# Encoder layer: two gated FFNs, windowed and dilated attention, gated embedding

A Trainium2 kernel in Tile, and a series of changes to it. Each change is traced through the code, then its result is given.

The kernel carries 256 tokens of width 2048 through a gated FFN, an attention mixer, a second gated FFN and a gated per-layer embedding. Every fp32 operand of a projection is split by Scalar and Vector into a high and a low fp32r part, and TensorE sums three matmuls per block in one PSUM bank; `pair_product` computes gate and up together with seven instead of eight half-size products over the first four row blocks. Weights stream on the Sync queue through three `raw` slots, two more in each FFN pool, and six `wh` and `wl` slots, while the residual stream `h` stays in SBUF. Transposes of finished activations are deferred in `later` and emitted inside the next product, and the generator `residual` starts inside the last product of its stage. Each tag has a fixed number of slots, and a tile takes its slot at its first write, after the readers of the tile that held it before.

## The inputs

The reference program's inputs, by name, type and shape:

~~~text
x: float32 [1, 256, 2048]
p: float32 [1, 1, 256, 256]
ffn1_pre_g: float32 [1, 2048]
ffn1_w_gate: float32 [1, 2048, 5632]
ffn1_w_up: float32 [1, 2048, 5632]
ffn1_w_down: float32 [1, 5632, 2048]
ffn1_post_g: float32 [1, 2048]
mix_pre_g: float32 [1, 2048]
w_qkv: float32 [1, 2048, 6144]
na_rpb: float32 [1, 4, 15, 31]
out_g: float32 [1, 2048]
w_o: float32 [1, 2048, 2048]
mix_post_g: float32 [1, 2048]
ffn2_pre_g: float32 [1, 2048]
ffn2_w_gate: float32 [1, 2048, 5632]
ffn2_w_up: float32 [1, 2048, 5632]
ffn2_w_down: float32 [1, 5632, 2048]
ffn2_post_g: float32 [1, 2048]
ple_pre_g: float32 [1, 2048]
w_ple_gate: float32 [1, 2048, 2048]
w_ple_proj: float32 [1, 256, 2048]
ple_post_g: float32 [1, 2048]
~~~

## The kernel

This version passes the check below.

~~~python
from contextlib import ExitStack
import concourse.bass as bass
import concourse.tile as tile
from concourse import mybir
from concourse.masks import make_identity
from concourse._compat import with_exitstack
F32 = mybir.dt.float32
F32R = mybir.dt.float32r
AF = mybir.ActivationFunctionType
ALU = mybir.AluOpType
AX = mybir.AxisListType
PSUM = bass.MemoryType.PSUM
P = 128
D = 2048
S = 256
NT = S // P
DFF = 5632
PLE = 256
HD = 128
GW = 64
NB = 512
KB = NB // P
EPS = 1e-6
FF_GROUPS = (3, 3, 3, 2)
SUPER = 8
MID = 3
BIG = 3.0e38
@with_exitstack
def encoder_layer(ctx: ExitStack, tc: tile.TileContext, a: dict, out: bass.AP):
    nc = tc.nc
    const = ctx.enter_context(tc.tile_pool(name="const", bufs=1))
    resid = ctx.enter_context(tc.tile_pool(name="resid", bufs=1))
    acts = ctx.enter_context(tc.tile_pool(name="acts", bufs=1))
    wpool = ctx.enter_context(tc.tile_pool(name="wpool", bufs=3))
    gpool = ctx.enter_context(tc.tile_pool(name="gpool", bufs=2))
    work = ctx.enter_context(tc.tile_pool(name="work", bufs=2))
    small = ctx.enter_context(tc.tile_pool(name="small", bufs=4))
    ps_acc = ctx.enter_context(tc.tile_pool(name="ps_acc", bufs=4, space=PSUM))
    ps_tr = ctx.enter_context(tc.tile_pool(name="ps_tr", bufs=2, space=PSUM))
    ps_o = ctx.enter_context(tc.tile_pool(name="ps_o", bufs=2, space=PSUM))
    ident = const.tile([P, P], F32, name="ident")
    make_identity(nc, ident)
    mhalf = const.tile([P, 16], F32, name="mhalf")
    nc.gpsimd.memset(mhalf, -0.5)
    def load_rows(w, r0, n, c0, pool=wpool, bufs=3):
        raw = pool.tile([P, 4, NB], F32, name="raw", bufs=bufs)
        rows_ = w[r0 : r0 + n * P, c0 : c0 + NB]
        raw_loads.append(nc.sync.dma_start(raw[:, :n], rows_.rearrange("(k p) n -> p k n", p=P)))
        return raw
    def split(raw):
        n = raw.shape[1]
        wh = wpool.tile([P, 2, NB], F32R, name="wh", bufs=6)
        wl = wpool.tile([P, 2, NB], F32R, name="wl", bufs=6)
        nc.scalar.copy(wh[:, :n], raw)
        nc.vector.tensor_tensor(wl[:, :n], raw, wh[:, :n].bitcast(F32), op=ALU.subtract)
        return [(wh[:, i], wl[:, i]) for i in range(n)]
    def load_parts(w, r0, nk, c0):
        parts = []
        for k0 in range(0, nk, 4):
            n = min(4, nk - k0)
            raw = load_rows(w, r0 + k0 * P, n, c0)
            for j in range(0, n, 2):
                parts += split(raw[:, j : min(j + 2, n)])
        return parts
    def mac(acc, xs, parts, first=False, last=False):
        for i, ((xh, xl), (wh, wl)) in enumerate(zip(xs, parts)):
            lead, tail = first and i == 0, last and i == len(parts) - 1
            nc.tensor.matmul(acc, xh, wh, start=lead, stop=False)
            nc.tensor.matmul(acc, xl, wh, start=False, stop=False)
            nc.tensor.matmul(acc, xh, wl, start=False, stop=tail)
    def of_tile(lhs, t):
        tok = slice(t * P, (t + 1) * P)
        return [(hi[:, tok], lo[:, tok]) for hi, lo in lhs]
    later, raw_loads, ffn_pool = [], [], [None]
    def product(
        acc, lhs, w, r0, c0, first=True, last=True, steps=None, ahead=None, mid=None, jobs=True
    ):
        nk = len(lhs)
        s0 = 0
        for n in steps or [nk % SUPER] * (nk % SUPER > 0) + [SUPER] * (nk // SUPER):
            if ahead is not None:
                ahead(s0)
            parts = load_parts(w, r0 + s0 * P, n, c0)
            for t in range(NT):
                xs = of_tile(lhs[s0 : s0 + n], t)
                lead, tail = first and s0 == 0, last and s0 + n == nk
                cut = n - MID if mid is not None and t == NT - 1 and s0 + n == nk else 0
                if cut > 0:
                    mac(acc[t], xs[:cut], parts[:cut], first=lead)
                    lead = False
                if mid is not None and t == NT - 1 and s0 + n == nk:
                    mid()
                cut = max(cut, 0)
                mac(acc[t], xs[cut:], parts[cut:], first=lead, last=tail)
            s0 += n
            if jobs:
                run_later()
    def run_later():
        for job in later:
            job()
        later.clear()
    def pair_product(lhs, sums, wa, ca, wb, cb):
        a11, a12 = of_tile(lhs[:2], 0), of_tile(lhs[2:4], 0)
        a22 = of_tile(lhs[2:4], 1)
        s1, s2, s3, s4 = sums
        nk = len(lhs)
        def bank(x):
            if x == "s":
                return ps_o.tile([P, NB], F32, name="pair_s", tag="o")
            return ps_acc.tile([P, NB], F32, name=f"pair_{x}", tag="acc")
        def part(name):
            return ffn_pool[0].tile([P, NB], F32, name=name, tag="part", bufs=6)
        def add(out_, x, y):
            nc.vector.tensor_tensor(out_, x, y, op=ALU.add)
        def rest(w, k, c, accs_, first=False, last=False):
            parts = load_parts(w, k * P, 4, c)
            for t, acc in accs_:
                mac(acc, of_tile(lhs[k : k + 4], t), parts, first=first, last=last)
        ra = load_rows(wa, 0, 4, ca, pool=ffn_pool[0], bufs=2)
        rb = load_rows(wb, 0, 4, cb, pool=ffn_pool[0], bufs=2)
        x = bank("s")
        mac(x, a11, split(ra[:, :2]), first=True, last=True)
        p1 = part("p1")
        nc.scalar.copy(p1, x)
        add(ra[:, :2], ra[:, :2], rb[:, :2])
        x = bank("s")
        mac(x, s1, split(ra[:, :2]), first=True, last=True)
        r5 = part("r5")
        nc.scalar.copy(r5, x)
        v, z = bank("v"), bank("z")
        rest(wb, 4, cb, [(1, v), (0, z)], first=True)
        run_later()
        add(ra[:, :2], ra[:, :2], rb[:, 2:])
        x = bank("s")
        mac(x, s2, split(ra[:, :2]), first=True, last=True)
        w_ = part("w")
        add(w_, x, p1)
        mac(z, s4, split(rb[:, 2:]))
        add(rb[:, 2:], rb[:, :2], rb[:, 2:])
        rest(wb, 8, cb, [(1, v), (0, z)])
        x = bank("s")
        mac(x, s3, split(rb[:, 2:]), first=True, last=True)
        v_ = part("v")
        add(v_, x, w_)
        nc.vector.tensor_tensor(w_, r5, w_, op=ALU.subtract)
        nc.vector.tensor_tensor(r5, r5, v_, op=ALU.subtract)
        y, x = bank("y"), bank("x")
        mac(y, a12, split(ra[:, 2:]), first=True)
        add(ra[:, :2], ra[:, :2], ra[:, 2:])
        rest(wb, 12, cb, [(1, v), (0, z)], last=True)
        add(r5, v, r5)
        add(w_, z, w_)
        mac(x, a22, split(ra[:, :2]), first=True)
        for k in (4, 8, 12):
            rest(wa, k, ca, [(0, y), (1, x)], last=k == 12)
        assert nk == 16
        add(p1, y, p1)
        add(v_, x, v_)
        return (p1, v_), (w_, r5)
    def accs(name):
        return [ps_acc.tile([P, NB], F32, name=f"{name}{t}", tag="acc") for t in range(NT)]
    def gain(g, c0, name):
        t = gpool.tile([P, NB], F32, name=name, tag="gain")
        nc.sync.dma_start(t, bass.AP(tensor=g.tensor, offset=g.offset + c0, ap=[[0, P], [1, NB]]))
        return t
    def rsqrt_mean(v, n, scale):
        m = small.tile([P, 1], F32, name="m")
        r = small.tile([P, 1], F32, name="r", bufs=30)
        c = scale * scale
        nc.vector.tensor_reduce(m, v, axis=AX.X, op=ALU.add)
        nc.gpsimd.tensor_scalar(m, m, c / n, c * EPS, op0=ALU.mult, op1=ALU.add)
        nc.gpsimd.tensor_tensor(r, m, mhalf[:, :1], op=ALU.pow)
        return r
    def squares(x, acc_col):
        sq = work.tile([P, NB], F32, name="sq", tag="sq")
        nc.scalar.activation(sq, x, AF.Square, accum_out=acc_col)
    def transposed_split(x, hi, lo, t, g=None, tag="sq"):
        tr = ps_tr.tile([P, KB, P], F32, name="tr", tag="tr")
        for k in range(KB):
            nc.tensor.transpose(tr[:, k], x[:, k * P : (k + 1) * P], ident)
        tok = slice(t * P, (t + 1) * P)
        if g is not None:
            y = work.tile([P, KB, P], F32, name="y_g", tag=tag)
            nc.vector.tensor_tensor(y, tr, g.unsqueeze(2).broadcast_to([P, KB, P]), op=ALU.mult)
            tr = y
        nc.scalar.copy(hi[:, :, tok], tr)
        nc.vector.tensor_tensor(lo[:, :, tok], tr, hi[:, :, tok].bitcast(F32), op=ALU.subtract)
        return tr
    def token_sums(a11, a12, a21, a22):
        hi, lo = (
            acts.tile([P, 2, 2, 2, P], F32R, name=f"sums_{x}", tag=f"sums_{x}") for x in "hl"
        )
        y = [work.tile([P, 2, 2, P], F32, name="y_s", tag="sq") for _ in range(2)]
        nc.vector.tensor_tensor(y[0][:, 0], a21, a22, op=ALU.subtract)
        nc.vector.tensor_tensor(y[0][:, 1], y[0][:, 0], a11, op=ALU.subtract)
        nc.vector.tensor_tensor(y[1][:, 0], a11, a21, op=ALU.subtract)
        nc.vector.tensor_tensor(y[1][:, 1], a12, y[0][:, 1], op=ALU.add)
        for i in range(2):
            nc.scalar.copy(hi[:, i], y[i])
            nc.vector.tensor_tensor(lo[:, i], y[i], hi[:, i].bitcast(F32), op=ALU.subtract)
        return [
            [(hi[:, i, j, k], lo[:, i, j, k]) for k in range(2)] for i in range(2) for j in range(2)
        ]
    def new_split(pool, name, bufs):
        hi = pool.tile([P, KB, S], F32R, name=f"{name}_h", tag=f"{name}_h", bufs=bufs)
        lo = pool.tile([P, KB, S], F32R, name=f"{name}_l", tag=f"{name}_l", bufs=bufs)
        return hi, lo
    def rows(blocks):
        return [(hi[:, k], lo[:, k]) for hi, lo in blocks for k in range(KB)]
    h = resid.tile([P, NT, D], F32, name="h")
    row_g = const.tile([P, 5, D // P], F32, name="row_g")
    nc.sync.dma_start(row_g, a["row_gT"].rearrange("p (i k) -> p i k", i=5))
    xT = a["xT"].rearrange("(k p) s -> p k s", p=P)
    x_blocks = [new_split(acts, "u", D // NB) for _ in range(D // NB)]
    x_first = []
    def load_x(k):
        if k % 2:
            return
        hi, lo = (u[:, k % KB : k % KB + 2] for u in x_blocks[k // KB])
        xb = work.tile([P, 2, S], F32, name="xb", tag="y0" if k < KB else "hg")
        nc.sync.dma_start(xb, xT[:, k : k + 2])
        for i in range(2):
            g = row_g[:, 0, k + i : k + i + 1]
            nc.scalar.activation(hi[:, i], xb[:, i], AF.Copy, scale=g)
            nc.vector.scalar_tensor_tensor(
                lo[:, i], xb[:, i], g, hi[:, i].bitcast(F32), op0=ALU.mult, op1=ALU.subtract
            )
        if k < KB:
            x_first.append(xb)
    def load_h(k):
        t = k // KB - NT
        if t < 0:
            return
        with tc.issue_after(raw_loads[-1].ins):
            nc.sync.dma_start(h[:, t], a["x"][t * P : (t + 1) * P])
    def prenorm_factor(t):
        ss = small.tile([P, D // NB], F32, name="ssh")
        for b in range(D // NB):
            squares(h[:, t, b * NB : (b + 1) * NB], ss[:, b : b + 1])
        return rsqrt_mean(ss, D, 1.0)
    def residual(fg, ssf, scale, blocks, rs, g, sums=None):
        blocks += [new_split(acts, "u", D // NB) for _ in range(D // NB)]
        r, y0 = [], []
        for b0 in range(0, D // NB, 2):
            for t in range(NT):
                if b0 == 0:
                    r.append(rsqrt_mean(ssf[t], D, scale))
                for b in range(b0, b0 + 2):
                    cols = slice(b * NB, (b + 1) * NB)
                    nc.vector.scalar_tensor_tensor(
                        h[:, t, cols], fg[:, t, cols], r[t], h[:, t, cols], op0=ALU.mult, op1=ALU.add
                    )
                    y = transposed_split(
                        h[:, t, cols], *blocks[b], t, g[:, b * KB : (b + 1) * KB],
                        tag="y0" if b == 0 else "sq",
                    )
                    if b == 0:
                        y0.append(y)
                yield
        if sums is not None:
            later.append(lambda: sums.extend(token_sums(*(y[:, i : i + 2] for y in y0 for i in (0, 2)))))
        later.append(lambda: rs.extend(prenorm_factor(t) for t in range(NT)))
    def square_sums():
        return [small.tile([P, D // NB], F32, name="ssf") for _ in range(NT)]
    def swiglu(pool, f, ssf, res, blocks, rs, sums, w_gate, w_up, w_down, g_post):
        lhs = rows(blocks)
        ffn_pool[0] = pool
        f0 = 0
        def gated(x, t):
            y = pool.tile([P, NB], F32, name="gs", bufs=3)
            nc.scalar.activation(y, x, AF.Silu, scale=rs[t])
            return y
        for gi, ng in enumerate(FF_GROUPS):
            hid = []
            for nb in range(f0, f0 + ng):
                c0 = nb * NB
                if nb > 0:
                    gate, up = pair_product(lhs, sums, w_gate, c0, w_up, c0)
                    gs = [gated(gate[t], t) for t in range(NT)]
                else:
                    gate, up = accs("gate"), accs("up")
                    if rs is None:
                        steps = [1, 1] + [2] * 7
                        product(gate, lhs, w_gate, 0, c0, steps=steps, ahead=load_x)
                        for i, x in enumerate(x_first):
                            g = row_g[:, 0, 2 * i : 2 * i + 2].unsqueeze(2).broadcast_to([P, 2, S])
                            nc.vector.tensor_tensor(x, x, g, op=ALU.mult)
                        a1, a2 = x_first
                        half = [slice(t * P, (t + 1) * P) for t in range(NT)]
                        sums += token_sums(*(x[:, :, h_] for h_ in half for x in (a1, a2)))
                        product(up, lhs, w_up, 0, c0, steps=[4] * 4, ahead=load_h)
                        rs = [prenorm_factor(t) for t in range(NT)]
                        gs = [gated(gate[t], t) for t in range(NT)]
                    else:
                        product(gate, lhs, w_gate, 0, c0)
                        gs = [gated(gate[t], t) for t in range(NT)]
                        product(up, lhs, w_up, 0, c0)
                split_ = new_split(pool, "hid", 3)
                for t in range(NT):
                    y = up[t] if nb > 0 else pool.tile([P, NB], F32, name="hm", tag="part", bufs=6)
                    nc.vector.scalar_tensor_tensor(y, up[t], rs[t], gs[t], op0=ALU.mult, op1=ALU.mult)
                    later.append(lambda y=y, s_=split_, t=t: transposed_split(y, *s_, t))
                hid.append(split_)
            last = gi == len(FF_GROUPS) - 1
            hrows = rows(hid)
            for b in range(D // NB):
                gp = gain(g_post, b * NB, "g_post") if last else None
                acc = accs("down")
                def down_out(t):
                    f_t = f[:, t, b * NB : (b + 1) * NB]
                    if gi == 0:
                        nc.scalar.copy(f_t, acc[t])
                    else:
                        nc.vector.tensor_tensor(f_t, f_t, acc[t], op=ALU.add)
                    if last:
                        squares(f_t, ssf[t][:, b : b + 1])
                        nc.vector.tensor_tensor(f_t, f_t, gp, op=ALU.mult)
                def mid():
                    down_out(0)
                    if last and b == D // NB - 1:
                        next(res)
                product(acc, hrows, w_down, f0 * NB, b * NB, steps=[KB] * ng if b == 0 else None, mid=mid)
                down_out(1)
            f0 += ng
    with tc.tile_pool(name="ffn1", bufs=2) as pool:
        f = pool.tile([P, NT, D], F32, name="f", bufs=1)
        ssf, u_blocks, u_rs = square_sums(), [], []
        res = residual(f, ssf, 2.0, u_blocks, u_rs, row_g[:, 1])
        swiglu(
            pool, f, ssf, res, x_blocks, None, [],
            a["ffn1_w_gate"], a["ffn1_w_up"], a["ffn1_w_down"], a["ffn1_post_g"],
        )
        list(res)
    rs = u_rs
    mix = ctx.enter_context(ExitStack())
    pool = mix.enter_context(tc.tile_pool(name="mix", bufs=1))
    with ExitStack() as att:
        mconst = att.enter_context(tc.tile_pool(name="mconst", bufs=1))
        attn = att.enter_context(tc.tile_pool(name="attn", bufs=1))
        dil_bias = mconst.tile([P, NT, S], F32, name="dil_bias")
        nc.sync.dma_start(dil_bias, a["dil_bias"].rearrange("(t p) k -> p t k", p=P))
        na_mask = attn.tile([P, NT, S], F32, name="na_mask", tag="y", bufs=2)
        nc.sync.dma_start(na_mask, a["na_mask"].rearrange("(t p) k -> p t k", p=P))
        na_bias = [
            pool.tile([P, KB, S], F32, name="na_bias", tag=f"hid_{x}", bufs=4) for x in "hl"
        ]
        for t in range(NT):
            nc.sync.dma_start(na_bias[t], a["na_bias"][t * P : (t + 1) * P].rearrange("p (h k) -> p h k", h=KB))
            mask = na_mask[:, t].unsqueeze(1).broadcast_to([P, KB, S])
            nc.vector.tensor_tensor(na_bias[t], na_bias[t], mask, op=ALU.add)
        rope = mconst.tile([P, NT, 2, HD], F32, name="rope")
        nc.sync.dma_start(rope, a["rope"].rearrange("(t p) c d -> p t c d", p=P))
        lhs = rows(u_blocks)
        rq = []
        def query_factor():
            for t in range(NT):
                r = small.tile([P, 1], F32, name="rq", bufs=2)
                nc.vector.tensor_scalar(r, rs[t], HD**-0.5, 0.0, op0=ALU.mult, op1=ALU.add)
                rq.append(r)
        later.append(query_factor)
        def heads_transposed(acc, fac, rotate, name):
            hi, lo = (attn.tile([P, KB, S], F32R, name=f"{name}_{x}") for x in "hl")
            def turn(y, t):
                tr = ps_tr.tile([P, KB, P], F32, name="tr", tag="tr")
                for k in range(KB):
                    nc.tensor.transpose(tr[:, k], y[:, k].rearrange("p a d -> p (a d)"), ident)
                tok = slice(t * P, (t + 1) * P)
                nc.scalar.copy(hi[:, :, tok], tr)
                nc.vector.tensor_tensor(lo[:, :, tok], tr, hi[:, :, tok].bitcast(F32), op=ALU.subtract)
            for t in range(NT):
                y = attn.tile([P, KB, 2, HD // 2], F32, name="y", tag="y", bufs=2)
                src = acc[t].rearrange("p (h a d) -> p h a d", a=2, d=HD // 2)
                if rotate:
                    z = work.tile([P, KB, 2, HD // 2], F32, name="z", tag="sq")
                    cos = rope[:, t, 0].unsqueeze(1).broadcast_to([P, KB, HD])
                    nsin = rope[:, t, 1, : HD // 2].unsqueeze(1).broadcast_to([P, KB, HD // 2])
                    sin = rope[:, t, 1, HD // 2 :].unsqueeze(1).broadcast_to([P, KB, HD // 2])
                    nc.vector.scalar_tensor_tensor(
                        y.rearrange("p h a d -> p h (a d)"), acc[t].rearrange("p (h d) -> p h d", d=HD),
                        fac[t], cos, op0=ALU.mult, op1=ALU.mult,
                    )
                    nc.vector.scalar_tensor_tensor(
                        z[:, :, 0], src[:, :, 1], fac[t], nsin, op0=ALU.mult, op1=ALU.mult
                    )
                    nc.vector.scalar_tensor_tensor(
                        z[:, :, 1], src[:, :, 0], fac[t], sin, op0=ALU.mult, op1=ALU.mult
                    )
                    nc.vector.tensor_tensor(y, y, z, op=ALU.add)
                else:
                    nc.scalar.activation(y, src, AF.Copy, scale=fac[t])
                later.append(lambda y=y, t=t: turn(y, t))
            return hi, lo
        def attend(qT, kT, v, bias, o_split, g):
            for t in range(NT):
                tok = slice(t * P, (t + 1) * P)
                o = ps_o.tile([P, KB, HD], F32, name="o", tag="o")
                den = small.tile([P, KB], F32, name="den")
                for h0 in range(0, KB, 2):
                    sc = ps_tr.tile([P, 2, S], F32, name="sc", tag="tr")
                    pr = attn.tile([P, 2, S], F32, name="pr", bufs=2)
                    for j in range(2):
                        hh = h0 + j
                        for i, (x, y) in enumerate(((0, 0), (1, 0), (0, 1))):
                            nc.tensor.matmul(
                                sc[:, j], qT[x][:, hh, tok], kT[y][:, hh], start=i == 0, stop=i == 2
                            )
                    for j in range(2):
                        hh = h0 + j
                        sb = attn.tile([P, S], F32, name="sb", bufs=2)
                        nmax = small.tile([P, 1], F32, name="nmax")
                        nc.vector.tensor_tensor_reduce(
                            sb, sc[:, j], bias(t, hh), -1.0, BIG,
                            op0=ALU.add, op1=ALU.min, accum_out=nmax,
                        )
                        nc.scalar.activation(
                            pr[:, j], sb, AF.Exp, bias=nmax, scale=-1.0, accum_out=den[:, hh : hh + 1]
                        )
                    pt = ps_tr.tile([P, 2, NT, P], F32, name="pt", tag="tr")
                    for j in range(2):
                        for kt in range(NT):
                            nc.tensor.transpose(pt[:, j, kt], pr[:, j, kt * P : (kt + 1) * P], ident)
                    pts = attn.tile([P, 2, NT, P], F32, name="pts", bufs=2)
                    nc.scalar.copy(pts, pt)
                    for j in range(2):
                        hh = h0 + j
                        for kt in range(NT):
                            nc.tensor.matmul(
                                o[:, hh], pts[:, j, kt], v[:, kt, hh * HD : (hh + 1) * HD],
                                start=kt == 0, stop=kt == NT - 1,
                            )
                sq = work.tile([P, KB, HD], F32, name="sq", tag="sq")
                nc.scalar.activation(sq, o, AF.Square)
                ss = small.tile([P, KB], F32, name="sso")
                nc.vector.tensor_reduce(ss, sq, axis=AX.X, op=ALU.add)
                d2 = small.tile([P, KB], F32, name="d2")
                nc.vector.scalar_tensor_tensor(d2, den, HD * EPS, den, op0=ALU.mult, op1=ALU.mult)
                nc.vector.tensor_tensor(ss, ss, d2, op=ALU.add)
                nc.vector.tensor_scalar(ss, ss, 1.0 / HD, 0.0, op0=ALU.mult, op1=ALU.add)
                ro = small.tile([P, KB], F32, name="ro")
                nc.gpsimd.tensor_tensor(ro, ss, mhalf[:, :KB], op=ALU.pow)
                on = work.tile([P, KB, HD], F32, name="on", tag="hg")
                nc.vector.tensor_tensor(
                    on, o, ro.unsqueeze(2).broadcast_to([P, KB, HD]), op=ALU.mult
                )
                on = on.rearrange("p h d -> p (h d)")
                later.append(lambda on=on, t=t: transposed_split(on, *o_split, t, g, tag="y0"))
        w_na, w_dil = 4 * HD, 12 * HD
        o_blocks = []
        for g in range(4):
            if g == 0:
                c = (0, w_na, 2 * w_na)
            else:
                c = tuple(3 * w_na + i * w_dil + (g - 1) * NB for i in range(3))
            acc = accs("q")
            product(acc, lhs, a["w_qkv"], 0, c[0])
            qT = heads_transposed(acc, rq, g > 0, "qT")
            acc = accs("k")
            product(acc, lhs, a["w_qkv"], 0, c[1])
            kT = heads_transposed(acc, rs, g > 0, "kT")
            acc = accs("v")
            product(acc, lhs, a["w_qkv"], 0, c[2])
            v = attn.tile([P, NT, NB], F32, name="v")
            for t in range(NT):
                nc.scalar.activation(v[:, t], acc[t], AF.Copy, scale=rs[t])
            o_split = new_split(pool, "hid", 4)
            if g == 0:
                bias = lambda t, hh: na_bias[t][:, hh]
            else:
                bias = lambda t, hh: dil_bias[:, t]
            attend(qT, kT, v, bias, o_split, row_g[:, 4, g * KB : (g + 1) * KB])
            o_blocks.append(o_split)
    lhs = rows(o_blocks)
    pool2 = mix.enter_context(tc.tile_pool(name="mix_f", bufs=1))
    f = pool2.tile([P, NT, D], F32, name="f")
    ssf, u_blocks, u_sums, rs = square_sums(), [], [], []
    res = residual(f, ssf, 1.0, u_blocks, rs, row_g[:, 2], u_sums)
    early = 12
    def mix_out(b, acc, t, gp):
        squares(acc[t], ssf[t][:, b : b + 1])
        nc.vector.tensor_tensor(f[:, t, b * NB : (b + 1) * NB], acc[t], gp, op=ALU.mult)
    started = []
    for b in range(2):
        acc = accs("mo")
        product(acc, lhs[:early], a["w_o"], 0, b * NB, last=False, jobs=b > 0)
        started.append(acc)
    for b in range(D // NB):
        gp = gain(a["mix_post_g"], b * NB, "g_post")
        acc = started[b] if b < 2 else accs("mo")
        def mid():
            mix_out(b, acc, 0, gp)
            if b == D // NB - 1:
                next(res)
        k0 = early if b < 2 else 0
        product(acc, lhs[k0:], a["w_o"], k0 * P, b * NB, first=k0 == 0, mid=mid)
        mix_out(b, acc, 1, gp)
    list(res)
    mix.close()
    ffn2 = ctx.enter_context(ExitStack())
    f_pool = ffn2.enter_context(tc.tile_pool(name="f2", bufs=1, side="right"))
    p_h = work.tile([P, PLE // P, S], F32R, name="p_h", tag="hg")
    p_l = work.tile([P, PLE // P, S], F32R, name="p_l", tag="hg")
    with tc.tile_pool(name="ffn2", bufs=2) as pool:
        pT = pool.tile([P, PLE // P, S], F32, name="pT", tag="part", bufs=6)
        nc.sync.dma_start(pT, a["pT"].rearrange("(k p) s -> p k s", p=P))
        nc.scalar.copy(p_h, pT)
        nc.vector.tensor_tensor(p_l, pT, p_h.bitcast(F32), op=ALU.subtract)
        f = f_pool.tile([P, NT, D], F32, name="f")
        ssf, ple_blocks, ple_rs = square_sums(), [], []
        res = residual(f, ssf, 2.0, ple_blocks, ple_rs, row_g[:, 3])
        swiglu(
            pool, f, ssf, res, u_blocks, rs, u_sums,
            a["ffn2_w_gate"], a["ffn2_w_up"], a["ffn2_w_down"], a["ffn2_post_g"],
        )
    pool = ctx.enter_context(tc.tile_pool(name="ple", bufs=1))
    p_rows = [(p_h[:, k], p_l[:, k]) for k in range(PLE // P)]
    pp = []
    for b in range(D // NB):
        acc = accs("pp")
        product(acc, p_rows, a["w_ple_proj"], 0, b * NB)
        for t in range(NT):
            y = pool.tile([P, NB], F32, name="pp", bufs=NT * D // NB)
            nc.scalar.copy(y, acc[t])
            pp.append(y)
    list(res)
    ffn2.close()
    rs = ple_rs
    lhs = rows(ple_blocks)
    z = pool.tile([P, NT, D], F32, name="z")
    ssz = square_sums()
    for b in range(D // NB):
        cols = slice(b * NB, (b + 1) * NB)
        gp = gain(a["ple_post_g"], b * NB, "g_post")
        acc = accs("pg")
        product(acc, lhs, a["w_ple_gate"], 0, b * NB)
        for t in range(NT):
            s = pool.tile([P, NB], F32, name="sig", bufs=2)
            nc.scalar.activation(s, acc[t], AF.Sigmoid, scale=rs[t])
            nc.vector.tensor_tensor(s, s, pp[b * NT + t], op=ALU.mult)
            squares(s, ssz[t][:, b : b + 1])
            nc.vector.tensor_tensor(z[:, t, cols], s, gp, op=ALU.mult)
    for t in range(NT):
        r = rsqrt_mean(ssz[t], D, 1.0)
        for b in range(D // NB):
            cols = slice(b * NB, (b + 1) * NB)
            nc.vector.scalar_tensor_tensor(
                z[:, t, cols], z[:, t, cols], r, h[:, t, cols], op0=ALU.mult, op1=ALU.add
            )
            nc.sync.dma_start(out[t * P : (t + 1) * P, cols], z[:, t, cols])
def _shape_constants():
    import numpy as np
    inv = np.float32(10000.0) ** (-np.arange(0, HD, 2, dtype=np.float32) / np.float32(HD))
    ang = np.arange(S, dtype=np.float32)[:, None] * inv.astype(np.float32)[None, :]
    cos, sin = np.cos(ang).astype(np.float32), np.sin(ang).astype(np.float32)
    rope = np.stack([cos, cos, -sin, sin], axis=1).reshape(S, 2, HD)
    i, j = np.arange(S)[:, None], np.arange(S)[None, :]
    count = np.zeros((S, S), np.int64)
    for window, dil in ((128, 1), (512, 4), (2048, 16)):
        reach = window // (2 * dil)
        count += ((i - j) % dil == 0) & (np.abs(i // dil - j // dil) <= reach)
    dil_bias = np.where(count > 0, np.log(np.maximum(count, 1)), -1e30).astype(np.float32)
    qc, kc = np.arange(S)[:, None] % GW, np.arange(S)[None, :] % GW
    q0 = np.clip(qc - 8, 0, GW - 16)
    na_mask = np.where((kc >= q0) & (kc < q0 + 16), 0.0, -1e30).astype(np.float32)
    return {"rope": rope, "dil_bias": dil_bias, "na_mask": na_mask}
def _bias_rows(rpb):
    import numpy as np
    i, j = np.arange(S)[:, None], np.arange(S)[None, :]
    dr = j // GW - i // GW + 7
    dc = np.clip(j % GW - i % GW + 15, 0, 30)
    return rpb[:, dr, dc].transpose(1, 0, 2).reshape(S, -1)
_WEIGHTS = [
    "ffn1_w_gate", "ffn1_w_up", "ffn1_w_down", "w_qkv", "w_o",
    "ffn2_w_gate", "ffn2_w_up", "ffn2_w_down", "w_ple_gate", "w_ple_proj",
]
_ROW_GAINS = ["ffn1_pre_g", "mix_pre_g", "ffn2_pre_g", "ple_pre_g", "out_g"]
_GAINS = ["ffn1_post_g", "mix_post_g", "ffn2_post_g", "ple_post_g"]
def kernel(**inputs):
    import numpy as np
    import concourse.bacc as bacc
    from concourse.bass_utils import run_bass_kernel_spmd
    x = np.asarray(inputs["x"])[0]
    arrays = {
        "x": x,
        "xT": x.T,
        "pT": np.asarray(inputs["p"])[0, 0].T,
        "row_gT": np.concatenate(
            [np.asarray(inputs[n])[0].reshape(D // P, P).T for n in _ROW_GAINS], axis=1
        ),
        "na_bias": _bias_rows(np.asarray(inputs["na_rpb"])[0]),
    }
    for name in _WEIGHTS + _GAINS:
        arrays[name] = np.asarray(inputs[name])[0]
    arrays.update(_shape_constants())
    arrays = {k: np.ascontiguousarray(v) for k, v in arrays.items()}
    nc = bacc.Bacc("TRN2", target_bir_lowering=False, num_devices=1, dynamic_dma_scratch_size=512)
    aps = {
        k: nc.dram_tensor(f"in_{k}", v.shape, mybir.dt.from_np(v.dtype), kind="ExternalInput").ap()
        for k, v in arrays.items()
    }
    out = nc.dram_tensor("out", (S, D), F32, kind="ExternalOutput").ap()
    with tile.TileContext(nc) as tc:
        encoder_layer(tc, aps, out)
    r = run_bass_kernel_spmd(nc, [{f"in_{k}": v for k, v in arrays.items()}], core_ids=[0])
    return r.results[0]["out"].reshape(1, S, D)
~~~

## The check

Each version is built for the chip and then run in the instruction-level simulator with its race detector on. The run must end, and the outputs must be finite and agree with the reference within bounds. A version can fail by a data race (a PSUM bank conflict among them), a semaphore race, a deadlock, NaN or inf, wrong values, a read of memory that it has not written, or a refusal by the build. The simulator fills memory that was never written with NaN and refuses most reads of bytes that still belong to an earlier tile. Tile gives a tile its slot at its first write; tiles of one tag take their slots in the order in which the code first writes them, while other ready work may be reordered; a deadlock over slots is found when the kernel is built.

## Change 1, to the kernel above

~~~diff
--- before.py
+++ after.py
@@ -32,12 +32,11 @@
     resid = ctx.enter_context(tc.tile_pool(name="resid", bufs=1))
     acts = ctx.enter_context(tc.tile_pool(name="acts", bufs=1))
     wpool = ctx.enter_context(tc.tile_pool(name="wpool", bufs=3))
-    gpool = ctx.enter_context(tc.tile_pool(name="gpool", bufs=2))
+    gpool = ctx.enter_context(tc.tile_pool(name="gpool", bufs=1))
     work = ctx.enter_context(tc.tile_pool(name="work", bufs=2))
     small = ctx.enter_context(tc.tile_pool(name="small", bufs=4))
-    ps_acc = ctx.enter_context(tc.tile_pool(name="ps_acc", bufs=4, space=PSUM))
+    ps_acc = ctx.enter_context(tc.tile_pool(name="ps_acc", bufs=6, space=PSUM))
     ps_tr = ctx.enter_context(tc.tile_pool(name="ps_tr", bufs=2, space=PSUM))
-    ps_o = ctx.enter_context(tc.tile_pool(name="ps_o", bufs=2, space=PSUM))
     ident = const.tile([P, P], F32, name="ident")
     make_identity(nc, ident)
     mhalf = const.tile([P, 16], F32, name="mhalf")
@@ -105,8 +104,6 @@
         s1, s2, s3, s4 = sums
         nk = len(lhs)
         def bank(x):
-            if x == "s":
-                return ps_o.tile([P, NB], F32, name="pair_s", tag="o")
             return ps_acc.tile([P, NB], F32, name=f"pair_{x}", tag="acc")
         def part(name):
             return ffn_pool[0].tile([P, NB], F32, name=name, tag="part", bufs=6)
@@ -118,12 +115,12 @@
                 mac(acc, of_tile(lhs[k : k + 4], t), parts, first=first, last=last)
         ra = load_rows(wa, 0, 4, ca, pool=ffn_pool[0], bufs=2)
         rb = load_rows(wb, 0, 4, cb, pool=ffn_pool[0], bufs=2)
-        x = bank("s")
+        x = bank("x")
         mac(x, a11, split(ra[:, :2]), first=True, last=True)
         p1 = part("p1")
         nc.scalar.copy(p1, x)
         add(ra[:, :2], ra[:, :2], rb[:, :2])
-        x = bank("s")
+        x = bank("x")
         mac(x, s1, split(ra[:, :2]), first=True, last=True)
         r5 = part("r5")
         nc.scalar.copy(r5, x)
@@ -131,14 +128,14 @@
         rest(wb, 4, cb, [(1, v), (0, z)], first=True)
         run_later()
         add(ra[:, :2], ra[:, :2], rb[:, 2:])
-        x = bank("s")
+        x = bank("x")
         mac(x, s2, split(ra[:, :2]), first=True, last=True)
         w_ = part("w")
         add(w_, x, p1)
         mac(z, s4, split(rb[:, 2:]))
         add(rb[:, 2:], rb[:, :2], rb[:, 2:])
         rest(wb, 8, cb, [(1, v), (0, z)])
-        x = bank("s")
+        x = bank("x")
         mac(x, s3, split(rb[:, 2:]), first=True, last=True)
         v_ = part("v")
         add(v_, x, w_)
@@ -217,16 +214,15 @@
         if k % 2:
             return
         hi, lo = (u[:, k % KB : k % KB + 2] for u in x_blocks[k // KB])
-        xb = work.tile([P, 2, S], F32, name="xb", tag="y0" if k < KB else "hg")
+        xb = work.tile([P, 2, S], F32, name="xb", tag="hg")
         nc.sync.dma_start(xb, xT[:, k : k + 2])
-        for i in range(2):
-            g = row_g[:, 0, k + i : k + i + 1]
-            nc.scalar.activation(hi[:, i], xb[:, i], AF.Copy, scale=g)
-            nc.vector.scalar_tensor_tensor(
-                lo[:, i], xb[:, i], g, hi[:, i].bitcast(F32), op0=ALU.mult, op1=ALU.subtract
-            )
+        xg = work.tile([P, 2, S], F32, name="xg", tag="y0" if k < KB else "sq")
+        g = row_g[:, 0, k : k + 2]
+        nc.vector.tensor_tensor(xg, xb, g.unsqueeze(2).broadcast_to([P, 2, S]), op=ALU.mult)
+        nc.scalar.copy(hi, xg)
+        nc.vector.tensor_tensor(lo, xg, hi.bitcast(F32), op=ALU.subtract)
         if k < KB:
-            x_first.append(xb)
+            x_first.append(xg)
     def load_h(k):
         t = k // KB - NT
         if t < 0:
@@ -267,8 +263,10 @@
         ffn_pool[0] = pool
         f0 = 0
         def gated(x, t):
+            s = pool.tile([P, NB], F32, name="sig", bufs=1)
+            nc.scalar.activation(s, x, AF.Sigmoid, scale=rs[t])
             y = pool.tile([P, NB], F32, name="gs", bufs=3)
-            nc.scalar.activation(y, x, AF.Silu, scale=rs[t])
+            nc.vector.scalar_tensor_tensor(y, x, rs[t], s, op0=ALU.mult, op1=ALU.mult)
             return y
         for gi, ng in enumerate(FF_GROUPS):
             hid = []
@@ -282,9 +280,6 @@
                     if rs is None:
                         steps = [1, 1] + [2] * 7
                         product(gate, lhs, w_gate, 0, c0, steps=steps, ahead=load_x)
-                        for i, x in enumerate(x_first):
-                            g = row_g[:, 0, 2 * i : 2 * i + 2].unsqueeze(2).broadcast_to([P, 2, S])
-                            nc.vector.tensor_tensor(x, x, g, op=ALU.mult)
                         a1, a2 = x_first
                         half = [slice(t * P, (t + 1) * P) for t in range(NT)]
                         sums += token_sums(*(x[:, :, h_] for h_ in half for x in (a1, a2)))
@@ -319,7 +314,7 @@
                     down_out(0)
                     if last and b == D // NB - 1:
                         next(res)
-                product(acc, hrows, w_down, f0 * NB, b * NB, steps=[KB] * ng if b == 0 else None, mid=mid)
+                product(acc, hrows, w_down, f0 * NB, b * NB, steps=[KB] * ng, mid=mid)
                 down_out(1)
             f0 += ng
     with tc.tile_pool(name="ffn1", bufs=2) as pool:
@@ -393,7 +388,7 @@
         def attend(qT, kT, v, bias, o_split, g):
             for t in range(NT):
                 tok = slice(t * P, (t + 1) * P)
-                o = ps_o.tile([P, KB, HD], F32, name="o", tag="o")
+                o = ps_acc.tile([P, KB, HD], F32, name="o", tag="acc")
                 den = small.tile([P, KB], F32, name="den")
                 for h0 in range(0, KB, 2):
                     sc = ps_tr.tile([P, 2, S], F32, name="sc", tag="tr")
@@ -443,7 +438,7 @@
                     on, o, ro.unsqueeze(2).broadcast_to([P, KB, HD]), op=ALU.mult
                 )
                 on = on.rearrange("p h d -> p (h d)")
-                later.append(lambda on=on, t=t: transposed_split(on, *o_split, t, g, tag="y0"))
+                later.append(lambda on=on, t=t: transposed_split(on, *o_split, t, g))
         w_na, w_dil = 4 * HD, 12 * HD
         o_blocks = []
         for g in range(4):
~~~

This change drops ps_o, moves its tiles into a six-slot ps_acc, cuts gpool to one slot, builds Silu from Sigmoid and a multiply, premultiplies load_x's input into xg, and adjusts some steps and tags. Two things are to be checked: whether the acc tiles of pair_product and attend always obtain a slot in write order, and whether x_first's xg tiles stay intact, gain applied once, until token_sums reads them.

`ps_acc` with `bufs=6` and `ps_tr` with `bufs=2` make up the eight banks of "PSUM — Partial Sum Buffer" in the Trainium skill. A `pair_product` call first writes eight acc tiles: x, x, `v`, `z`, x, x, `y`, x. The seventh and eighth can take the banks of the first two, which `nc.scalar.copy(p1, x)` and `nc.scalar.copy(r5, x)` release; the call's results live in `part` tiles. Each `attend` group writes two acc tiles each for q, k and v, then two `o`. All are read into SBUF, `o` by the Square and by the multiply into `on`. Each release depends only on earlier code, so slots come in write order.

`steps = [1, 1] + [2] * 7` calls `load_x` at 0, 1, 2, 4 up to 14, and odd values return. Only 0 and 2 lie below `KB`, so two xg tiles fill the two `y0` slots and the other six use `sq`. Each is `xb` times `g` once; the copy to `hi` and the subtraction only read it. The next `y0` writer is `residual`, behind `token_sums`.

Verdict: it passes the check.

Result: the version passed the check.

## Change 2, on top of change 1

~~~diff
--- before.py
+++ after.py
@@ -32,11 +32,12 @@
     resid = ctx.enter_context(tc.tile_pool(name="resid", bufs=1))
     acts = ctx.enter_context(tc.tile_pool(name="acts", bufs=1))
     wpool = ctx.enter_context(tc.tile_pool(name="wpool", bufs=3))
-    gpool = ctx.enter_context(tc.tile_pool(name="gpool", bufs=1))
+    gpool = ctx.enter_context(tc.tile_pool(name="gpool", bufs=2))
     work = ctx.enter_context(tc.tile_pool(name="work", bufs=2))
     small = ctx.enter_context(tc.tile_pool(name="small", bufs=4))
-    ps_acc = ctx.enter_context(tc.tile_pool(name="ps_acc", bufs=6, space=PSUM))
+    ps_acc = ctx.enter_context(tc.tile_pool(name="ps_acc", bufs=4, space=PSUM))
     ps_tr = ctx.enter_context(tc.tile_pool(name="ps_tr", bufs=2, space=PSUM))
+    ps_o = ctx.enter_context(tc.tile_pool(name="ps_o", bufs=2, space=PSUM))
     ident = const.tile([P, P], F32, name="ident")
     make_identity(nc, ident)
     mhalf = const.tile([P, 16], F32, name="mhalf")
@@ -115,12 +116,12 @@
                 mac(acc, of_tile(lhs[k : k + 4], t), parts, first=first, last=last)
         ra = load_rows(wa, 0, 4, ca, pool=ffn_pool[0], bufs=2)
         rb = load_rows(wb, 0, 4, cb, pool=ffn_pool[0], bufs=2)
-        x = bank("x")
+        x = bank("s")
         mac(x, a11, split(ra[:, :2]), first=True, last=True)
         p1 = part("p1")
         nc.scalar.copy(p1, x)
         add(ra[:, :2], ra[:, :2], rb[:, :2])
-        x = bank("x")
+        x = bank("s")
         mac(x, s1, split(ra[:, :2]), first=True, last=True)
         r5 = part("r5")
         nc.scalar.copy(r5, x)
@@ -128,7 +129,7 @@
         rest(wb, 4, cb, [(1, v), (0, z)], first=True)
         run_later()
         add(ra[:, :2], ra[:, :2], rb[:, 2:])
-        x = bank("x")
+        x = bank("s")
         mac(x, s2, split(ra[:, :2]), first=True, last=True)
         w_ = part("w")
         add(w_, x, p1)
@@ -314,7 +315,7 @@
                     down_out(0)
                     if last and b == D // NB - 1:
                         next(res)
-                product(acc, hrows, w_down, f0 * NB, b * NB, steps=[KB] * ng, mid=mid)
+                product(acc, hrows, w_down, f0 * NB, b * NB, steps=[KB] * ng if b == 0 else None, mid=mid)
                 down_out(1)
             f0 += ng
     with tc.tile_pool(name="ffn1", bufs=2) as pool:
~~~

This change restores two gpool slots, a four-slot ps_acc, a two-slot ps_o pool and the default down-projection steps, while pair_product's bank still allocates every tile from ps_acc. Two things are to be checked: whether pair_product and the early w_o products never need more than four acc tiles held at once, and whether the second gain slot fits in SBUF beside the sig tile.

Every `bank` call allocates tag `acc`, now four slots, in the order x, x, `v`, `z`, x, x, `y`, x. The fifth and sixth tiles take the slots that the copies to `p1` and `r5` release. `y` takes the fifth's after `add(w_, x, p1)`, and the last x takes the sixth's after `add(v_, x, w_)`. At the end `v`, `z`, `y` and x hold at most four. Block 0 of an FFN holds two gate and two up tiles, again four. The early `w_o` products fill four with `started`; the two `o` tiles before them leave once `on` is written, and b=2 follows `mix_out` of b=0. The releases of `v` and `z` need the fifth and sixth tiles, which fit beside them, and no release needs a fifth slot. `ps_o` receives no tile.

In KiB, const 0.875, resid 16, acts 40, wpool 72, gpool 4, work 12 and small 2 make 146.875. ffn1 has f 16, raw 16, part 12, gs 6, sig 2 and hid 24, together 76. The sum, 222.875 of 224, leaves 1.125 for `dynamic_dma_scratch_size=512`. ffn2 has 60 beside the 16 of `f_pool`, the same sum.

Verdict: it passes the check.

Result: the version passed the check.

## Change 3, on top of change 1

~~~diff
--- before.py
+++ after.py
@@ -248,7 +248,7 @@
                     )
                     y = transposed_split(
                         h[:, t, cols], *blocks[b], t, g[:, b * KB : (b + 1) * KB],
-                        tag="y0" if b == 0 else "sq",
+                        tag="y0" if b == 0 else "hg",
                     )
                     if b == 0:
                         y0.append(y)
~~~

In residual, the gained transpose y_g of every block but the first moves from tag sq to tag hg of the work pool. Two things are to be checked: whether y_g in the ffn2 residual can obtain an hg slot given the lifetimes of p_h and p_l, and whether the earlier xb and on tiles of tag hg are fully read before residual reuses their slots.

`p_h` and `p_l` fill both `hg` slots from the start of ffn2 until the last matmul of `product(acc, p_rows, a["w_ple_proj"], 0, b * NB)`. In the last down product `next(res)` handles t=0: block 0 goes to `y0`, block 1 to `hg`, where y_g has to wait. Its transposes need only a `ps_tr` bank, and it holds one of two. The rest of the second down tile, `down_out(1)` and the four pp products use acc, raw, wh, wl, `sq` and the ple pool; none reads this y_g. The generator resumes only at `list(res)`, behind those products in the code. That ready work goes ahead, the fourth pp product reads `p_h` and `p_l` for the last time, and both slots come free.

Each `xb` has one reader, the multiply into xg, during ffn1's first gate product. The `on` tiles are read by deferred transposes; the last two run in the early `w_o` product with b=1, since `jobs=b > 0`, ahead of the mixer's `next(res)`. A slot changes hands only after those reads.

Verdict: it passes the check.

Result: the version passed the check.

## Change 4, on top of change 1

~~~diff
--- before.py
+++ after.py
@@ -280,6 +280,9 @@
                     if rs is None:
                         steps = [1, 1] + [2] * 7
                         product(gate, lhs, w_gate, 0, c0, steps=steps, ahead=load_x)
+                        for i, x in enumerate(x_first):
+                            g = row_g[:, 0, 2 * i : 2 * i + 2].unsqueeze(2).broadcast_to([P, 2, S])
+                            nc.vector.tensor_tensor(x, x, g, op=ALU.mult)
                         a1, a2 = x_first
                         half = [slice(t * P, (t + 1) * P) for t in range(NT)]
                         sums += token_sums(*(x[:, :, h_] for h_ in half for x in (a1, a2)))
~~~

After the first gate product, this change adds a loop that multiplies each tile of x_first in place by its two row_g columns, ahead of token_sums. Two things are to be checked: whether the in-place multiply is ordered after load_x's reads of xg for hi and lo, and whether the x_first tiles carry the pre-norm gain exactly once when token_sums reads them.

`load_x` reads each xg twice, in `nc.scalar.copy(hi, xg)` and in the subtraction that writes `lo`. The new loop writes the same tile, and a write after those reads waits for them because accesses to a tile are tracked. So `hi` and `lo` keep x times g, and the first place holds.

`x_first` holds the xg tiles for k=0 and k=2, already multiplied by `row_g[:, 0, k : k + 2]`. The loop takes `row_g[:, 0, 2 * i : 2 * i + 2]`, which for i=0 and i=1 are columns 0:2 and 2:4, the same ones again. `token_sums` therefore combines x·g², while `a11`, `a12` and `a22` in `pair_product` come from `lhs` with x·g.

The seven-product scheme cancels terms only if both are built from one matrix. `w_` adds the `s2` product to `p1`, `v_` adds the `s3` product, and `r5` and `z` take `s1` and `s4`. For blocks 1 to 10 the second token half of gate and both halves of up are wrong once any of the first 512 values of `ffn1_pre_g` is neither 0 nor 1, and the error reaches `h`.

Verdict: it gives wrong values.

Result: the version gave wrong values.

~~~text
output 0 (1, 256, 2048): relative error 4.439e-02 (under 2e-2 is asked for); farthest at (0, 208, 235): -4.138258457183838 for -10.853287696838379
~~~

## Change 5, on top of change 1

~~~diff
--- before.py
+++ after.py
@@ -292,7 +292,7 @@
                         product(up, lhs, w_up, 0, c0)
                 split_ = new_split(pool, "hid", 3)
                 for t in range(NT):
-                    y = up[t] if nb > 0 else pool.tile([P, NB], F32, name="hm", tag="part", bufs=6)
+                    y = pool.tile([P, NB], F32, name="hm")
                     nc.vector.scalar_tensor_tensor(y, up[t], rs[t], gs[t], op0=ALU.mult, op1=ALU.mult)
                     later.append(lambda y=y, s_=split_, t=t: transposed_split(y, *s_, t))
                 hid.append(split_)
@@ -495,7 +495,7 @@
     p_h = work.tile([P, PLE // P, S], F32R, name="p_h", tag="hg")
     p_l = work.tile([P, PLE // P, S], F32R, name="p_l", tag="hg")
     with tc.tile_pool(name="ffn2", bufs=2) as pool:
-        pT = pool.tile([P, PLE // P, S], F32, name="pT", tag="part", bufs=6)
+        pT = pool.tile([P, PLE // P, S], F32, name="pT", tag="hm")
         nc.sync.dma_start(pT, a["pT"].rearrange("(k p) s -> p k s", p=P))
         nc.scalar.copy(p_h, pT)
         nc.vector.tensor_tensor(p_l, pT, p_h.bitcast(F32), op=ALU.subtract)
~~~

The gated hidden product y now always goes to a new tile hm with the pool's default two slots, instead of to up[t] or a part tile, and pT takes tag hm. Two things are to be checked: whether each hm slot is released by its deferred transposed_split before its next writer needs it, and whether the ffn1 and ffn2 pools with the hm slots fit in SBUF.

Each block writes two hm tiles, one per t, and the pool's default gives hm two slots. Their only readers are the transposes of the deferred `transposed_split`. Those jobs run in the next `pair_product` at `run_later()`, or after the first step of the group's first down product. Both come before the next block's `nc.vector.scalar_tensor_tensor(y, up[t], rs[t], gs[t], op0=ALU.mult, op1=ALU.mult)`. The slots turn over without a circle.

The Trainium skill's page "SBUF — State Buffer" gives 224 KiB per partition. Open before ffn1, in KiB, are const 0.875, resid 16, acts 40, wpool 72, gpool 2, work 12 and small 2 (64 slots padded to 32 bytes): 144.875. ffn1 needs f 16, raw 16, part 12, gs 6, sig 2, hid 24 and now hm 4, together 80; part keeps its six slots because `part` still uses them. The sum is 224.875, over 224 before any scratch.

ffn2 with 64 beside the 16 of `f_pool` overflows equally, but ffn1 is allocated first, so the build refuses there.

Verdict: the build refuses it.

Result: the version was refused by the build.

~~~text
ValueError: Not enough space for pool "ffn1" with 80 kb per partition, max_allocated=0 in MemoryType.SB. There was 78.46875 kb per partition left
  Pool allocated at kernel.py:320
  line 597, in kernel: encoder_layer(tc, aps, out)
~~~

## Change 6, on top of change 1

~~~diff
--- before.py
+++ after.py
@@ -171,7 +171,7 @@
     def squares(x, acc_col):
         sq = work.tile([P, NB], F32, name="sq", tag="sq")
         nc.scalar.activation(sq, x, AF.Square, accum_out=acc_col)
-    def transposed_split(x, hi, lo, t, g=None, tag="sq"):
+    def transposed_split(x, hi, lo, t, g=None, tag="hg"):
         tr = ps_tr.tile([P, KB, P], F32, name="tr", tag="tr")
         for k in range(KB):
             nc.tensor.transpose(tr[:, k], x[:, k * P : (k + 1) * P], ident)
@@ -187,7 +187,7 @@
         hi, lo = (
             acts.tile([P, 2, 2, 2, P], F32R, name=f"sums_{x}", tag=f"sums_{x}") for x in "hl"
         )
-        y = [work.tile([P, 2, 2, P], F32, name="y_s", tag="sq") for _ in range(2)]
+        y = [work.tile([P, 2, 2, P], F32, name="y_s", tag="hg") for _ in range(2)]
         nc.vector.tensor_tensor(y[0][:, 0], a21, a22, op=ALU.subtract)
         nc.vector.tensor_tensor(y[0][:, 1], y[0][:, 0], a11, op=ALU.subtract)
         nc.vector.tensor_tensor(y[1][:, 0], a11, a21, op=ALU.subtract)
~~~

The default tag of transposed_split and the tag of token_sums' y_s tiles both change from sq to hg in the work pool. Two things are to be checked: whether attend's deferred y_g tiles can obtain hg slots beside the two on tiles, and whether the y_s tiles of the token_sums call deferred into ffn2 can obtain hg slots beside p_h and p_l.

In `attend` two `on` tiles fill the two `hg` slots. Each deferred `transposed_split` first transposes `on` into `tr`, and those four transposes are the only readers of `on`. y_g is written from `tr` afterwards, so it takes the slot its own `on` has just left. The next group's `on` comes later in the code. This place holds.

Before ffn2's `swiglu`, `p_h` and `p_l` take both `hg` slots, two of two. Their last readers are the matmuls of `product(acc, p_rows, a["w_ple_proj"], 0, b * NB)`, after all of ffn2. The deferred `token_sums` is emitted in ffn2's first gate product, and its first write, `nc.vector.tensor_tensor(y[0][:, 0], a21, a22, op=ALU.subtract)`, needs a third slot.

The circle closes through tag `acc`. y_s waits for `p_h` or `p_l`; they wait for the pp matmuls; the pp tiles are first written after every ffn2 acc tile. The second acc tile of block 1 needs `mac(x, s1, split(ra[:, :2]), first=True, last=True)`, and `s1` is copied from y_s. Nothing in the circle can go first.

Verdict: it deadlocks.

Result: the version deadlocked.

~~~text
DeadlockException: Deadlock detected!
Tile g_post_13761 (needed by I-13762, InstDMACopy from kernel.py::161) is waiting for a slot of tag 'gain' of pool 'gpool' (bufs=1); all of that tag's slots are held by g_post_13667.
Tile raw_9425 (needed by I-9426, InstDMACopy from kernel.py::47) is waiting for a slot of tag 'raw' (without tag= or offset=, a tile's tag is its name) of pool 'ffn2' (bufs=2); all of that tag's slots are held by raw_9095, raw_9097.
Tile y_s_8839 (needed by I-8841, InstTensorTensor from kernel.py::191) is waiting for a slot of tag 'hg' of pool 'work' (bufs=2); all of that tag's slots are held by p_h_8753, p_l_8754.
[cut]
~~~

## Change 7, to the kernel above

~~~diff
--- before.py
+++ after.py
@@ -443,7 +443,7 @@
                     on, o, ro.unsqueeze(2).broadcast_to([P, KB, HD]), op=ALU.mult
                 )
                 on = on.rearrange("p h d -> p (h d)")
-                later.append(lambda on=on, t=t: transposed_split(on, *o_split, t, g, tag="y0"))
+                later.append(lambda on=on, t=t: transposed_split(on, *o_split, t, g))
         w_na, w_dil = 4 * HD, 12 * HD
         o_blocks = []
         for g in range(4):
@@ -500,7 +500,7 @@
     p_h = work.tile([P, PLE // P, S], F32R, name="p_h", tag="hg")
     p_l = work.tile([P, PLE // P, S], F32R, name="p_l", tag="hg")
     with tc.tile_pool(name="ffn2", bufs=2) as pool:
-        pT = pool.tile([P, PLE // P, S], F32, name="pT", tag="part", bufs=6)
+        pT = pool.tile([P, PLE // P, S], F32, name="pT", tag="hm")
         nc.sync.dma_start(pT, a["pT"].rearrange("(k p) s -> p k s", p=P))
         nc.scalar.copy(p_h, pT)
         nc.vector.tensor_tensor(p_l, pT, p_h.bitcast(F32), op=ALU.subtract)
~~~

The deferred transposed_split in attend now uses its default tag sq instead of y0, and pT in ffn2 moves from tag part to a tag hm with the pool's default two slots. Two things are to be checked: whether the ffn2 pool with its hm slots fits in SBUF, and whether the sq slots turn over among y_g, z and attend's squares without a cyclic wait.

`pT` was one of the six `part` slots. With tag `hm` and no `bufs` it opens a tag of its own with the pool's two slots of 2 KiB, 4 KiB more, while `part` stays at six. ffn2 then holds, in KiB, raw 16, part 12, gs 6, hid 24 and hm 4, together 62. Beside it are const 0.875, resid 16, acts 40, wpool 72, gpool 4, work 12 and small 2, which make 146.875, and the 16 of `f` in `f_pool`, open since `ffn2.enter_context`. The sum is 224.875 against the 224 of a partition, before any scratch. ffn1 keeps its 74 and fits with 220.875, so ffn2 is the pool that cannot be placed.

The `sq` slots would turn over. z is read by the add into `y`, the Square's `sq` by `tensor_reduce`, and y_g by the copy to `hi` and the subtraction for `lo`. None of these readers needs a later `sq` tile, so no circle forms there. The build is refused for space in ffn2.

Verdict: the build refuses it.

Result: the version was refused by the build.

~~~text
ValueError: Not enough space for pool "ffn2" with 62 kb per partition, max_allocated=0 in MemoryType.SB. There was 60.46875 kb per partition left
  Pool allocated at kernel.py:502
  line 602, in kernel: encoder_layer(tc, aps, out)
~~~

## Change 8, to the kernel above

~~~diff
--- before.py
+++ after.py
@@ -267,8 +267,10 @@
         ffn_pool[0] = pool
         f0 = 0
         def gated(x, t):
+            s = pool.tile([P, NB], F32, name="sig", bufs=1)
+            nc.scalar.activation(s, x, AF.Sigmoid, scale=rs[t])
             y = pool.tile([P, NB], F32, name="gs", bufs=3)
-            nc.scalar.activation(y, x, AF.Silu, scale=rs[t])
+            nc.vector.scalar_tensor_tensor(y, x, rs[t], s, op0=ALU.mult, op1=ALU.mult)
             return y
         for gi, ng in enumerate(FF_GROUPS):
             hid = []
~~~

In gated, the Silu activation is replaced by a Sigmoid into a new one-slot tile sig, followed by a Vector multiply of x, rs[t] and sig into gs. Two things are to be checked: whether the ffn1 and ffn2 pools still fit in SBUF with sig added, and whether the single sig slot is released by its multiply before the next gated call writes it.

sig is [128, 512] fp32, 2 KiB in one slot. ffn1 holds, in KiB, f 16, raw 16, part 12, gs 6, hid 24 and now sig 2, together 76. The pools around it are const 0.875, resid 16, acts 40, wpool 72, gpool 4, work 12 and small 2, which make 146.875. The sum is 222.875 of 224, leaving 1.125 for `dynamic_dma_scratch_size=512` and small constants. ffn2 has no `f`: its 60 and the 16 of `f_pool` give the same 222.875. Both pools fit.

A `gated` call writes `s` on Scalar and reads it once, in `nc.vector.scalar_tensor_tensor(y, x, rs[t], s, op0=ALU.mult, op1=ALU.mult)`. The next call's Sigmoid takes the slot after that multiply. The multiply waits for `x`, `rs[t]`, `s` and one of three gs slots. A gs tile leaves with the product into `y` of its own block, emitted earlier than the third following call and needing no sig. No circle exists. The multiply yields (x·r)·sigmoid(x·r), which is Silu of x·r, so gs keeps its value.

Verdict: it passes the check.

Result: the version passed the check.
